# Spreading the latent RMSNorm scales across partitions, split into staged half-steps of the ordered main loop

A Trainium2 kernel in Tile, reviewed for correctness before it was run.

## The reference

~~~python
import math
import jax, jax.numpy as jnp
from jax import lax
import numpy as np
D_MODEL = 2048
BATCH = 1
SEQ = 1024
DEPTH = 1
MEM_LEN = 256
EPS = 1e-6
Q_BLOCK = 128
NEG_BIG = 1e9
MLA_HEADS = 8
MLA_NOPE = 128
MLA_ROPE = 64
MLA_V = 128
MLA_Q_RANK = 512
MLA_KV_RANK = 512
ROPE_THETA = 10000.0
NSA_HEADS = 4
NSA_DK = 192
NSA_DV = 128
CMP_LEN = 32
CMP_STRIDE = 16
SLC_LEN = 64
SLC_TOPN = 16
WIN = 512
MEM_HEADS = 4
MEM_DH = 128
MLA_WIDTH = MLA_HEADS * MLA_V
NSA_WIDTH = NSA_HEADS * NSA_DV
MEM_WIDTH = MEM_HEADS * MEM_DH
MIX_WIDTH = MLA_WIDTH + NSA_WIDTH + MEM_WIDTH
IN_SPLITS = (
    MLA_Q_RANK, MLA_KV_RANK, MLA_ROPE, MLA_WIDTH,
    NSA_HEADS * NSA_DK, NSA_DK, NSA_DV, NSA_DK, NSA_DV,
    NSA_DK, NSA_DV, 3 * NSA_HEADS, NSA_WIDTH,
    MEM_WIDTH, MEM_WIDTH,
)
D_IN = sum(IN_SPLITS)
kernel_name = "hybrid_mla_nsa_memory_block"
def rmsnorm(x, g):
    xf = x.astype(jnp.float32)
    y = xf * lax.rsqrt(jnp.mean(xf * xf, axis=-1, keepdims=True) + EPS)
    return (y * g.astype(jnp.float32)).astype(x.dtype)
def masked_softmax(s, mask):
    s = jnp.where(mask, s.astype(jnp.float32), -1e30)
    m = jnp.max(s, axis=-1, keepdims=True)
    p = jnp.exp(s - m) * mask
    return p / (jnp.sum(p, axis=-1, keepdims=True) + 1e-20)
def alibi_slopes(n):
    return 2.0 ** (-8.0 * jnp.arange(1, n + 1, dtype=jnp.float32) / n)
def apply_rope(x, cos, sin):
    x1, x2 = jnp.split(x.astype(jnp.float32), 2, axis=-1)
    return jnp.concatenate([x1 * cos - x2 * sin, x1 * sin + x2 * cos], axis=-1).astype(x.dtype)
def to_blocks(a):
    b, s = a.shape[:2]
    return jnp.moveaxis(a.reshape(b, s // Q_BLOCK, Q_BLOCK, *a.shape[2:]), 1, 0)
def from_blocks(a):
    a = jnp.moveaxis(a, 0, 1)
    return a.reshape(a.shape[0], -1, *a.shape[3:])
def mla_mixer(c_q, c_kv, k_rope, cos, sin, q_norm_g, w_uq, kv_norm_g, w_ukv):
    b, s, _ = c_q.shape
    q = (rmsnorm(c_q, q_norm_g) @ w_uq).reshape(b, s, MLA_HEADS, MLA_NOPE + MLA_ROPE)
    q = jnp.concatenate([q[..., :MLA_NOPE],
                         apply_rope(q[..., MLA_NOPE:], cos[:, None], sin[:, None])], axis=-1)
    kv = (rmsnorm(c_kv, kv_norm_g) @ w_ukv).reshape(b, s, MLA_HEADS, MLA_NOPE + MLA_V)
    k_pe = apply_rope(k_rope, cos, sin)
    k = jnp.concatenate([kv[..., :MLA_NOPE],
                         jnp.broadcast_to(k_pe[:, :, None], (b, s, MLA_HEADS, MLA_ROPE))], axis=-1)
    v = kv[..., MLA_NOPE:]
    scale = (MLA_NOPE + MLA_ROPE) ** -0.5
    kpos = jnp.arange(s)
    def block(args):
        qb, i = args
        qpos = i * Q_BLOCK + jnp.arange(Q_BLOCK)
        sc = jnp.einsum('bqhd,bkhd->bhqk', qb, k, preferred_element_type=jnp.float32) * scale
        p = masked_softmax(sc, kpos[None, :] <= qpos[:, None])
        return jnp.einsum('bhqk,bkhd->bqhd', p.astype(v.dtype), v)
    o = lax.map(block, (to_blocks(q), jnp.arange(s // Q_BLOCK)))
    return from_blocks(o).reshape(b, s, MLA_WIDTH)
def compress(a, pe, w1, w2):
    b, s, d = a.shape
    ch = a.reshape(b, s // CMP_STRIDE, CMP_STRIDE, d)
    blocks = jnp.concatenate([ch[:, :-1], ch[:, 1:]], axis=2) + pe
    return jax.nn.silu(blocks.reshape(b, -1, CMP_LEN * d) @ w1) @ w2
def nsa_mixer(q, k_c, v_c, k_s, v_s, k_w, v_w, gate_logits,
              cmp_pe_k, cmp_pe_v, cmp_w1k, cmp_w2k, cmp_w1v, cmp_w2v):
    b, s, _ = q.shape
    q = q.reshape(b, s, NSA_HEADS, NSA_DK)
    gates = jax.nn.sigmoid(gate_logits.astype(jnp.float32)).reshape(b, s, NSA_HEADS, 3)
    scale = NSA_DK ** -0.5
    slopes = alibi_slopes(NSA_HEADS)[None, :, None, None]
    k_cmp = compress(k_c, cmp_pe_k, cmp_w1k, cmp_w2k)
    v_cmp = compress(v_c, cmp_pe_v, cmp_w1v, cmp_w2v)
    n_c = k_cmp.shape[1]
    c_start = jnp.arange(n_c) * CMP_STRIDE
    cmp_end = c_start + CMP_LEN - 1
    cmp_pos = c_start.astype(jnp.float32) + (CMP_LEN - 1) / 2.0
    n_s = s // SLC_LEN
    top_n = min(SLC_TOPN, n_s)
    k_blk = k_s.reshape(b, n_s, SLC_LEN, NSA_DK)
    v_blk = v_s.reshape(b, n_s, SLC_LEN, NSA_DV)
    s_start = jnp.arange(n_s) * SLC_LEN
    overlap = ((c_start[:, None] < s_start[None, :] + SLC_LEN) &
               (c_start[:, None] + CMP_LEN > s_start[None, :])).astype(jnp.float32)
    j = jnp.arange(n_s)
    k_wp = jnp.pad(k_w, ((0, 0), (WIN, 0), (0, 0)))
    v_wp = jnp.pad(v_w, ((0, 0), (WIN, 0), (0, 0)))
    def block(args):
        qb, gb, i = args
        t = i * Q_BLOCK + jnp.arange(Q_BLOCK)
        tf = t.astype(jnp.float32)
        sc = jnp.einsum('bqhd,bnd->bhqn', qb, k_cmp, preferred_element_type=jnp.float32) * scale
        sc = sc - slopes * (tf[:, None] - cmp_pos[None, :])
        p_cmp = masked_softmax(sc, cmp_end[None, :] <= t[:, None])
        o_cmp = jnp.einsum('bhqn,bnd->bqhd', p_cmp.astype(v_cmp.dtype), v_cmp)
        imp = jnp.einsum('bhqn,nm->bqm', p_cmp, overlap)
        cur = t // SLC_LEN
        forced = (j[None, :] == 0) | (j[None, :] == cur[:, None]) | (j[None, :] == cur[:, None] - 1)
        imp = jnp.where(forced, NEG_BIG, imp)
        imp = jnp.where(j[None, :] > cur[:, None], -NEG_BIG, imp)
        _, idx = lax.top_k(imp, top_n)
        ks = jax.vmap(lambda kb, ix: kb[ix])(k_blk, idx)
        vs = jax.vmap(lambda vb, ix: vb[ix])(v_blk, idx).reshape(b, Q_BLOCK, top_n * SLC_LEN, NSA_DV)
        spos = (idx[..., None] * SLC_LEN + jnp.arange(SLC_LEN)).reshape(b, Q_BLOCK, top_n * SLC_LEN)
        ss = jnp.einsum('bqhd,bqnld->bhqnl', qb, ks, preferred_element_type=jnp.float32)
        ss = ss.reshape(b, NSA_HEADS, Q_BLOCK, top_n * SLC_LEN) * scale
        ss = ss - slopes * (tf[None, None, :, None] - spos[:, None].astype(jnp.float32))
        p_s = masked_softmax(ss, (spos <= t[None, :, None])[:, None])
        o_slc = jnp.einsum('bhqk,bqkd->bqhd', p_s.astype(vs.dtype), vs)
        kw = lax.dynamic_slice_in_dim(k_wp, i * Q_BLOCK, WIN + Q_BLOCK, axis=1)
        vw = lax.dynamic_slice_in_dim(v_wp, i * Q_BLOCK, WIN + Q_BLOCK, axis=1)
        wpos = i * Q_BLOCK - WIN + jnp.arange(WIN + Q_BLOCK)
        rel = t[:, None] - wpos[None, :]
        sw = jnp.einsum('bqhd,bkd->bhqk', qb, kw, preferred_element_type=jnp.float32) * scale
        sw = sw - slopes * rel.astype(jnp.float32)
        p_w = masked_softmax(sw, (rel >= 0) & (rel < WIN) & (wpos[None, :] >= 0))
        o_win = jnp.einsum('bhqk,bkd->bqhd', p_w.astype(vw.dtype), vw)
        o = gb[..., 0:1] * o_cmp + gb[..., 1:2] * o_slc + gb[..., 2:3] * o_win
        return o.astype(qb.dtype)
    o = lax.map(block, (to_blocks(q), to_blocks(gates), jnp.arange(s // Q_BLOCK)))
    return from_blocks(o).reshape(b, s, NSA_WIDTH)
def memory_mixer(q, mem, mem_norm_g, w_mem_kv):
    b, s, _ = q.shape
    q = q.reshape(b, s, MEM_HEADS, MEM_DH)
    kv = (rmsnorm(mem, mem_norm_g) @ w_mem_kv).reshape(b, mem.shape[1], 2, MEM_HEADS, MEM_DH)
    k, v = kv[:, :, 0], kv[:, :, 1]
    sc = jnp.einsum('bshd,bmhd->bhsm', q, k, preferred_element_type=jnp.float32) * MEM_DH ** -0.5
    p = jax.nn.softmax(sc, axis=-1)
    return jnp.einsum('bhsm,bmhd->bshd', p.astype(v.dtype), v).reshape(b, s, MEM_WIDTH)
def hybrid_layer(x, mem, cos, sin, norm_g, w_in, q_norm_g, w_uq, kv_norm_g, w_ukv,
                 cmp_pe_k, cmp_pe_v, cmp_w1k, cmp_w2k, cmp_w1v, cmp_w2v,
                 mem_norm_g, w_mem_kv, w_out):
    h = rmsnorm(x, norm_g) @ w_in
    offsets = np.cumsum(IN_SPLITS)[:-1].tolist()
    (c_q, c_kv, k_rope, z_mla, q_nsa, k_c, v_c, k_s, v_s, k_w, v_w, g_nsa, z_nsa,
     q_mem, z_mem) = jnp.split(h, offsets, axis=-1)
    o_mla = mla_mixer(c_q, c_kv, k_rope, cos, sin, q_norm_g, w_uq, kv_norm_g, w_ukv) * jax.nn.silu(z_mla)
    o_nsa = nsa_mixer(q_nsa, k_c, v_c, k_s, v_s, k_w, v_w, g_nsa,
                      cmp_pe_k, cmp_pe_v, cmp_w1k, cmp_w2k, cmp_w1v, cmp_w2v) * jax.nn.silu(z_nsa)
    o_mem = memory_mixer(q_mem, mem, mem_norm_g, w_mem_kv) * jax.nn.silu(z_mem)
    o = jnp.concatenate([o_mla, o_nsa, o_mem], axis=-1) @ w_out
    return x + o.astype(x.dtype)
def setup_inputs(seed: int = 0) -> dict:
    key = jax.random.key(seed)
    ks = jax.random.split(key, 20)
    def nrm(k, shape, scale):
        return jax.random.normal(k, shape, jnp.float32) * scale
    def gain(k, shape):
        return 1.0 + 0.01 * jax.random.normal(k, shape, jnp.float32)
    return {
        "x": nrm(ks[0], (BATCH, SEQ, D_MODEL), 1.0),
        "mem": nrm(ks[1], (BATCH, MEM_LEN, D_MODEL), 1.0),
        "norm_g": gain(ks[2], (DEPTH, D_MODEL)),
        "w_in": nrm(ks[3], (DEPTH, D_MODEL, D_IN), D_MODEL ** -0.5),
        "q_norm_g": gain(ks[4], (DEPTH, MLA_Q_RANK)),
        "w_uq": nrm(ks[5], (DEPTH, MLA_Q_RANK, MLA_HEADS * (MLA_NOPE + MLA_ROPE)), MLA_Q_RANK ** -0.5),
        "kv_norm_g": gain(ks[6], (DEPTH, MLA_KV_RANK)),
        "w_ukv": nrm(ks[7], (DEPTH, MLA_KV_RANK, MLA_HEADS * (MLA_NOPE + MLA_V)), MLA_KV_RANK ** -0.5),
        "cmp_pe_k": nrm(ks[8], (DEPTH, CMP_LEN, NSA_DK), 0.02),
        "cmp_pe_v": nrm(ks[9], (DEPTH, CMP_LEN, NSA_DV), 0.02),
        "cmp_w1k": nrm(ks[10], (DEPTH, CMP_LEN * NSA_DK, NSA_DK), (CMP_LEN * NSA_DK) ** -0.5),
        "cmp_w2k": nrm(ks[11], (DEPTH, NSA_DK, NSA_DK), NSA_DK ** -0.5),
        "cmp_w1v": nrm(ks[12], (DEPTH, CMP_LEN * NSA_DV, NSA_DV), (CMP_LEN * NSA_DV) ** -0.5),
        "cmp_w2v": nrm(ks[13], (DEPTH, NSA_DV, NSA_DV), NSA_DV ** -0.5),
        "mem_norm_g": gain(ks[14], (DEPTH, D_MODEL)),
        "w_mem_kv": nrm(ks[15], (DEPTH, D_MODEL, 2 * MEM_WIDTH), D_MODEL ** -0.5),
        "w_out": nrm(ks[16], (DEPTH, MIX_WIDTH, D_MODEL), MIX_WIDTH ** -0.5),
        "final_norm_g": gain(ks[17], (D_MODEL,)),
    }
def reference(x, mem, norm_g, w_in, q_norm_g, w_uq, kv_norm_g, w_ukv,
              cmp_pe_k, cmp_pe_v, cmp_w1k, cmp_w2k, cmp_w1v, cmp_w2v,
              mem_norm_g, w_mem_kv, w_out, final_norm_g):
    s = x.shape[1]
    pos = jnp.arange(s, dtype=jnp.float32)
    inv_freq = ROPE_THETA ** (-jnp.arange(0, MLA_ROPE, 2, dtype=jnp.float32) / MLA_ROPE)
    ang = pos[:, None] * inv_freq[None, :]
    cos, sin = jnp.cos(ang), jnp.sin(ang)
    for l in range(DEPTH):
        x = hybrid_layer(x, mem, cos, sin, norm_g[l], w_in[l], q_norm_g[l], w_uq[l],
                         kv_norm_g[l], w_ukv[l], cmp_pe_k[l], cmp_pe_v[l], cmp_w1k[l],
                         cmp_w2k[l], cmp_w1v[l], cmp_w2v[l], mem_norm_g[l], w_mem_kv[l], w_out[l])
    return rmsnorm(x, final_norm_g)
_drawn_inputs = setup_inputs
def setup_inputs(seed=0):
    import zlib
    import numpy as np
    out = dict(_drawn_inputs(seed))
    spreads = {}
    factors = {'norm_g': 8.0,
     'q_norm_g': 8.0,
     'kv_norm_g': 8.0,
     'cmp_pe_k': 8.0,
     'cmp_pe_v': 64.0,
     'cmp_w1k': 4.211,
     'cmp_w2k': 4.26,
     'mem_norm_g': 8.0,
     'final_norm_g': 31.896}
    for name, (base, spread) in spreads.items():
        noise = np.random.default_rng([zlib.crc32(name.encode()), seed]).standard_normal(out[name].shape)
        drawn = base * np.exp(spread * noise) if base else spread * noise
        out[name] = __import__('jax').numpy.asarray(drawn.astype(out[name].dtype))
    for name, factor in factors.items():
        out[name] = (out[name] * factor).astype(out[name].dtype)
    return out
~~~

## The kernel before

This version passed the check below.

Parts that the change does not touch are left out, as marked.

~~~python
from contextlib import ExitStack
import concourse.bass as bass
from concourse import mybir
from concourse._compat import with_exitstack
F32 = mybir.dt.float32
F32R = mybir.dt.float32r
AF = mybir.ActivationFunctionType
ALU = mybir.AluOpType
AX = mybir.AxisListType
P = 128
SEQ = 1024
DM = 2048
KT = DM // P
NQ = SEQ // P
EPS = 1e-6
BIG = 1e30
QS_MLA = 192.0 ** -0.5
QS_NSA = 192.0 ** -0.5
QS_MEM = 128.0 ** -0.5
SLOPES = [2.0 ** (-2.0 * (h + 1)) for h in range(4)]
KW = 1088
T_CQ = 0
T_CKV = 4
T_KCR = 8
T_KC = 9
T_VC = 10
T_KS = 11
T_KW = 12
T_KSW = 13
T_QM = 14
T_4 = 18
T_4R = 22
T_ZMLA = 24
T_ZNSA = 32
T_ZMEM = 36
N_TILES = 40
# ... lines 37 to 42 left out
def hybrid_block_kernel(ctx: ExitStack, tc, a, out):
    nc = tc.nc
    V, S, G, PE = nc.vector, nc.scalar, nc.gpsimd, nc.tensor
    cst = ctx.enter_context(tc.tile_pool(name="cst", bufs=1))
    sb = ctx.enter_context(tc.tile_pool(name="sb", bufs=1))
    ps = ctx.enter_context(tc.tile_pool(name="ps", bufs=1, space=bass.MemoryType.PSUM))
    dr = ctx.enter_context(tc.tile_pool(name="dr", bufs=1, space=bass.MemoryType.DRAM))
    uid = [0]
    def nm(s):
        uid[0] += 1
        return f"{s}_{uid[0]}"
    def big(dt=F32R):
        return sb.tile([P, 2048], dt, tag="big", bufs=16, name=nm("big"))
    def slot(dt=F32R):
        return sb.tile([P, KW], dt, tag="wh", bufs=8, name=nm("wh"))
    def whl():
        return slot()[:, :1024], slot()[:, :1024]
    def wraw():
        return sb.tile([P, 1024], F32, tag="wraw", bufs=3, name=nm("wraw"))
    def work(dt=F32):
        return sb.tile([P, 1024], dt, tag="work", bufs=4, name=nm("work"))
    def rs(dt=F32R):
        return sb.tile([P, 1024], dt, tag="rs", bufs=2, name=nm("rs"))
    def small():
        return sb.tile([P, 32], F32, tag="st", bufs=8, name=nm("st"))
    def psS():
        return ps.tile([P, 512], F32, tag="S", bufs=4, name=nm("S"))
    def psT():
        return ps.tile([P, 512], F32, tag="T", bufs=2, name=nm("T"))
    def psO():
        return ps.tile([P, 512], F32, tag="O", bufs=2, name=nm("O"))
    def psJ():
        return ps.tile([P, 512], F32, tag="O", bufs=2, name=nm("J"))
    def load(dst, src):
        nc.sync.dma_start(dst, src)
    def store(dst, src):
        nc.sync.dma_start(dst, src)
    def f(ap):
# ... lines 81 to 86 left out
    def split(hi, lo, src, scale=None):
        if scale is None:
            S.activation(hi, src, AF.Copy)
        else:
            S.activation(hi, src, AF.Copy, scale=scale)
        lo_of(lo, src, hi, scale)
    def mm3(dst, sh, sl, mh, ml, start, stop, shared=False):
        PE.matmul(dst, sh, mh, start=start, stop=False, skip_group_check=shared)
        PE.matmul(dst, sh, ml, start=False, stop=False, skip_group_check=shared)
        PE.matmul(dst, sl, mh, start=False, stop=stop, skip_group_check=shared)
    def rsqrt(dst, v, s, dim):
        V.tensor_scalar(v, v, 1.0 / dim, EPS, op0=ALU.mult, op1=ALU.add)
# ... lines 99 to 104 left out
    def const(name, shape, dt=F32):
        t = cst.tile(shape, dt, tag=name, name=name)
        load(t, a[name])
        return t
    def dram(name, shape):
        return dr.tile(shape, F32, name=name)
# ... lines 111 to 113 left out
    cd = [dram(f"c{j}", [P, SEQ]) for j in range(8)]
    rd = [dram(f"r{j}", [P, SEQ]) for j in range(2)]
    cs_d = [dram(f"cs{j}", [P, 2048]) for j in range(8)]
    kcrd = dram("kcr", [P, SEQ])
# ... lines 118 to 134 left out
    zd = [dram(f"z{j}", [P, SEQ]) for j in range(16)]
    ogT = [dram(f"og{j}", [P, SEQ]) for j in range(16)]
    def keep_split(o, dst, scale=None):
        t = big()
        split(t[:, :1024], t[:, 1024:], o, scale)
        store(dst[0], f(t[:, :1024]))
        store(dst[1], f(t[:, 1024:]))
    units = [(T_KCR, T_KC), (T_VC, T_KS), (0, 1), (2, 3), (4, 5), (6, 7), (T_QM, T_QM + 1), (T_QM + 2, T_QM + 3),
             (T_ZMEM, T_ZMEM + 1), (T_ZMEM + 2, T_ZMEM + 3), (T_KW, T_KSW), (T_4, T_4 + 1), (T_4 + 2, T_4 + 3),
             (T_4R, T_4R + 1)] + [(T_ZNSA + j, T_ZNSA + j + 1) for j in (0, 2)] + [(T_ZMLA + j, T_ZMLA + j + 1) for j in (0, 2, 4, 6)]
    NU = len(units)
    XH, XL = {}, {}
# ... lines 147 to 151 left out
    rcol = cst.tile([P, NQ], F32, name="rcol")
    gates = cst.tile([P, NQ, 12], F32, name="gates")
    def col_rsqrt(col, sq, n, dim, t=None):
        t = t or psT()
        for i in range(n):
            PE.matmul(t[:, 2 * i:2 * i + 2], sq[:, i * P:(i + 1) * P], ones[:, :2], start=True, stop=True)
        rsqrt(col, t[:, :2 * n].rearrange("p (i t) -> p i t", t=2)[:, :, 0], small()[:, :n], dim)
    def spread(dst, col, n, bank=None):
        for i0 in range(0, n, 4):
            t = (bank or psT)()
            m = min(4, n - i0)
            for j in range(i0, i0 + m, 2):
                dg = sb.tile([P, 256], F32, tag="og", bufs=2, name=nm("dg"))
                for i in (j, j + 1):
                    d = dg[:, (i - j) * P:(i - j) * P + P]
                    V.tensor_scalar(d, ident, col[:, i:i + 1], None, op0=ALU.mult)
                    PE.matmul(t[:, (i - i0) * P:(i - i0 + 1) * P], ones, d, start=True, stop=True)
            S.activation(dst[:, i0 * P:(i0 + m) * P], t[:, :m * P], AF.Copy)
    macc = sb.tile([P, 256], F32, tag="z", bufs=2, name="macc")
    mst = {"w": {}, "raw": {}}
    def mem_in(c):
# ... lines 173 to 179 left out
        for t in range(4):
# ... lines 181 to 183 left out
            else:
                sq = sb.tile([P, 256], F32, tag="og", bufs=2, name=nm("sq"))
# ... lines 186 to 191 left out
    def kv_prep(n):
        if n not in mst["raw"]:
            kv_raw(n, work())
        wr = mst["raw"].pop(n)
        wh, wl = whl()
        split(wh, wl, wr)
        mst["w"][n] = wh, wl
    def kv_mm(k):
        mh, ml = mst["m"]
        wh, wl = mst["w"].pop(k)
        q = slice((k % 4) * 256, (k % 4) * 256 + 256)
        for h in range(4):
            mm3(kps[h], wh[:, h * P:h * P + P], wl[:, h * P:h * P + P], mh[:, q], ml[:, q],
                k == 0 and h % 2 == 0, k == 15, True)
        for i in range(2):
            o = (k % 4) * 256 + i * P
            mm3(vps[i], mh[:, o:o + P], ml[:, o:o + P], wh[:, 512:], wl[:, 512:], k == 0, k == 15)
    rmc = small()
    def mem_spread():
        mst["R"] = sb.tile([P, 256], F32, tag="z", bufs=2, name="Rm")
        spread(mst["R"], rmc, 2, psS)
    def keep_slots(o, dst):
        hi, lo = whl()
        split(hi, lo, o)
        store(dst[:, :1024], f(hi))
        store(dst[:, 1024:], f(lo))
    def k_keep():
        km_ = slot(F32)[:, :1024]
# ... lines 220 to 247 left out
    TX = {}
# ... lines 249 to 254 left out
    tx = rs(F32)
    nat = [t[:, :268] for t in (psS(), psS(), psS(), psS(), psT(), psT(), psO(), psJ())]
    scaled = []
    for c in range(8):
# ... lines 259 to 262 left out
        for k in (2 * c, 2 * c + 1):
# ... lines 264 to 274 left out
            if k == 0:
                for h in hs:
                    load(xr[:, h], a["xT"][k][:, h])
                mg = const("mg", [P, KT])
                ones = const("ones", [P, P])
                ident = const("ident", [P, P])
            else:
                load(xr, a["xT"][k])
# ... lines 283 to 293 left out
            if scaled:
                S.activation(scaled[0][0], scaled[0][0], AF.Copy, scale=scaled.pop(0)[1])
            if k < 8:
                scaled.append((xr, g))
# ... lines 298 to 306 left out
            o = 268 * (k % 2)
            for i in range(NQ):
                hi, lo = parts[i // 4]
                r = slice((i % 4) * P, (i % 4) * P + P)
                mm3(nat[i], hi[:, r], lo[:, r], wh[:, o:o + 268], wl[:, o:o + 268], k == 0, k == KT - 1)
    vw = [work(), work()]
    for i in (0, 4, 1, 5, 2, 6, 3, 7):
        d = vw[i // 4][:, (i % 4) * 256:(i % 4) * 256 + 256]
        if i < 4:
            S.activation(d, nat[i][:, :256], AF.Copy)
            S.activation(gates[:, i, :], nat[i][:, 256:], AF.Copy)
        else:
            V.tensor_copy(d, nat[i][:, :256])
            V.tensor_copy(gates[:, i, :], nat[i][:, 256:])
    def nat_out(n):
# ... lines 322 to 328 left out
        for b, dst in enumerate((vsd, vwd)):
            for o, t in ((0, hi), (1024, lo)):
                store(dst[:, o + 4 * n * P:o + 4 * (n + 1) * P].rearrange("p (i c) -> p i c", c=P), f(t[:, :, b * P:b * P + P]))
    kb_ = [psO(), psJ()]
    kps = [kb_[h // 2][:, (h % 2) * 256:(h % 2) * 256 + 256] for h in range(4)]
    vps = [psT(), psT()]
    mask = const("mask", [P, 512])
    qg = const("qg", [P, 4])
# ... lines 337 to 348 left out
    def pos_rows():
        t = slot()
        S.activation(t[:64], rows["in"][:64, :KW], AF.Copy)
        store(posd, f(t[:64]))
    def ali_rows(n):
        b = big()
        for h in (n, n + 1):
            t = b[:64, (h % 2) * 1024:(h % 2) * 1024 + 1024]
            S.activation(t, rows["in2"][:64, :1024], AF.Copy, scale=SLOPES[h])
            store(alid[h], f(t))
    cmp_ = {}
    def cmp_small():
        t = sb.tile([P, 256], F32, tag="z", bufs=2, name="cin")
# ... lines 362 to 364 left out
        cmp_["hid"] = sb.tile([P, 256], F32, tag="z", bufs=2, name="hid")
    def deint(o, key, pe):
        hi = sb.tile([P, KW], F32R, tag="wh", bufs=8, name=nm("dh"))
        lo = sb.tile([P, KW], F32R, tag="wh", bufs=8, name=nm("dl"))
# ... lines 369 to 401 left out
    def kc_prep(c):
        wr = kraw.pop(c)
        cmp_["w"] = wh, wl = whl()
        split(wh[:, :768], wl[:, :768], wr)
# ... lines 406 to 412 left out
    def pre(y, o, n, width):
        t_ = psO()
        for t in range(2):
            PE.matmul(t_[:n, :64], y[:66, t * width + o:t * width + o + n], cmp_["sel"][:, t * 64:t * 64 + 64],
                      start=t == 0, stop=t == 1)
        return t_[:n, :64]
    def kc_mid():
        yk = cmp_["y"] = stage()
        S.activation(yk[:66, :384], cmp_["Yk"][:66, :384], AF.Copy)
    def kc_mid2():
        yk = cmp_["y"]
        S.activation(cmp_["hid"][:, :64], pre(yk, 0, 128, 192), AF.Silu)
        S.activation(cmp_["hid"][:64, 64:128], pre(yk, 128, 64, 192), AF.Silu)
    def w2_load():
        cmp_["w2"] = stage()
        load(cmp_["w2"][:, :640], a["w2"])
    def kc_end():
        w2 = cmp_["w2"]
        o = slot()
        t3 = psO()
        PE.matmul(t3[:, :64], w2[:, :128], cmp_["hid"][:, :64], start=True, stop=False)
        PE.matmul(t3[:, :64], w2[:64, 256:384], cmp_["hid"][:64, 64:128], start=False, stop=True)
        split(o[:, :64], o[:, 64:128], t3[:, :64])
        t4 = psO()
        PE.matmul(t4[:, :64], w2[:, 128:256], cmp_["hid"][:, :64], start=True, stop=False)
        PE.matmul(t4[:, :64], w2[:64, 384:512], cmp_["hid"][:64, 64:128], start=False, stop=True)
        split(o[:, 128:192], o[:, 192:256], t4[:, :64])
        store(kcd, f(o[:, :256]))
    def vc_start():
        deint(cmp_["in"], "v", cmp_["pes"][:, 64:96])
        cmp_["Yv"] = psJ()
    def vc_load(c):
        kraw["v"] = wraw()
        load(kraw["v"], a["w1v"][c])
    def vc_prep(c):
        wr = kraw.pop("v")
        cmp_["w"] = wh, wl = whl()
        split(wh, wl, wr)
    def vc_chunk(c):
        wh, wl = cmp_["w"]
        dh, dl = cmp_["v"]
        for t in range(4):
            k = 4 * c + t
            mm3(cmp_["Yv"][:66, :256], dh[:, k, :], dl[:, k, :], wh[:, t * 256:t * 256 + 256],
                wl[:, t * 256:t * 256 + 256], k == 0, k == 15)
    def vc_mid():
        yv = cmp_["y"] = stage()
        S.activation(yv[:66, :256], cmp_["Yv"][:66, :256], AF.Copy)
    def vc_mid2():
        yv = cmp_["y"]
        S.activation(cmp_["hid"][:, 128:192], pre(yv, 0, 128, 128), AF.Silu)
    vcd = dram("vc", [P, 256])
    def vc_end():
        w2 = cmp_["w2"]
        t5 = psO()
        PE.matmul(t5[:64, :128], cmp_["hid"][:, 128:192], w2[:, 512:640], start=True, stop=True)
        o = slot()
        G.memset(f(o[:, :256]), 0.0)
        split(o[:64, :128], o[:64, 128:256], t5[:64, :128])
        store(vcd, f(o[:, :256]))
    cacc = {}
    def c_sum(j, o):
        g = j // 4
        if j % 4 == 0:
            cacc[g] = rs(F32)
            S.activation(cacc[g], o, AF.Square)
        else:
            t = slot(F32)[:, :1024]
            S.activation(t, o, AF.Square)
            V.tensor_tensor(cacc[g], cacc[g], t, op=ALU.add)
    ccol = {}
    def c_col(g):
        ccol[g] = small()
        col_rsqrt(ccol[g][:, :NQ], cacc[g], NQ, 512)
    def c_spread(g):
        spread(cacc[g], ccol[g], NQ)
        store(rd[g], cacc[g])
    def c_load(j):
        t = big(F32)
        load(t[:, :1024], cd[j])
        load(t[:, 1024:], rd[j // 4])
        cmp_["c"] = t
    def c_scale(j):
        t, r = cmp_["c"][:, :1024], cmp_["c"][:, 1024:]
        V.scalar_tensor_tensor(t, t, (qg if j < 4 else kvg)[:, j % 4:j % 4 + 1], r, op0=ALU.mult, op1=ALU.mult)
        keep_split(t, (cs_d[j][:, :1024], cs_d[j][:, 1024:]))
    def k_load():
        t = big(F32)
        ka, kb_ = t[:, :1024], t[:, 1024:]
        x1, x2 = kcrd[64:96], kcrd[96:128]
        for g in range(4):
            load(ka[32 * g:32 * g + 32], x1 if g % 2 == 0 else x2)
            load(kb_[32 * g:32 * g + 32], x2 if g % 2 == 0 else x1)
        c, s = [slot(F32)[:, :1024] for _ in range(2)]
        load(c, a["kcos"])
        load(s, a["ksin"])
        cmp_["rope"] = ka, kb_, c, s
    def k_rope():
        ka, kb_, c, s = cmp_["rope"]
        V.tensor_tensor(ka, ka, c, op=ALU.mult)
        V.tensor_tensor(kb_, kb_, s, op=ALU.mult)
        V.tensor_tensor(ka, ka, kb_, op=ALU.add)
        keep_split(ka, (kped[:, :1024], kped[:, 1024:]))
    def flush(oj, p, O):
        z = sb.tile([P, 256], F32, tag="z", bufs=2, name=nm("z"))[:, :256]
        load(z, zd[oj][:, p * 256:p * 256 + 256])
        og = sb.tile([P, 256], F32, tag="og", bufs=2, name=nm("og"))
        V.tensor_tensor(og, O, z, op=ALU.mult)
        store(ogT[oj][:, p * 256:p * 256 + 256], og)
    def expo(dst, src, m, s):
        S.activation(dst, src, AF.Exp, bias=m, scale=-1.0, accum_out=s)
    mem = {}
    def mem_start(h):
        qh, ql = whl()
        load(f(qh), qmd[h][:, :1024])
        load(f(ql), qmd[h][:, 1024:])
        kv = rs()
        load(f(kv[:, :512]).rearrange("p (t c) -> p t c", t=2), kmd.rearrange("p (t x) -> p t x", t=2)[:, :, h * 256:h * 256 + 256])
        for o in range(2):
            load(f(kv[:, 512 + 256 * o:768 + 256 * o]).rearrange("p (k c) -> p k c", k=2),
                 vmd.rearrange("p (t k x) -> p t k x", t=2, k=2)[:, o, :, h * P:h * P + P])
        mem[h] = (qh, ql, kv)
    def mem_scores(h, p):
        qh, ql, kv = mem[h]
        A = psJ()
        for t in range(2):
            c = (2 * p + t) * P
            mm3(A[:, t * 256:t * 256 + 256], qh[:, c:c + P], ql[:, c:c + P], kv[:, :256], kv[:, 256:512], True, True)
        st = small()
        V.tensor_reduce(st[:, 0:2], A.rearrange("p (t c) -> p t c", t=2), axis=AX.X, op=ALU.min)
        Pt = slot(F32)[:, :512]
        for t in range(2):
            expo(Pt[:, t * 256:t * 256 + 256], A[:, t * 256:t * 256 + 256], st[:, t:t + 1], st[:, 2 + t:3 + t])
        mem["P"] = Pt, st
    def mem_scale():
        Pt, st = mem["P"]
        V.reciprocal(st[:, 4:6], st[:, 2:4])
        for t in range(2):
            V.tensor_scalar(Pt[:, t * 256:t * 256 + 256], Pt[:, t * 256:t * 256 + 256], st[:, 4 + t:5 + t], None, op0=ALU.mult)
    def mem_turn():
        Pt = mem["P"][0]
        T = psT()
        for t in range(2):
            for kt in range(2):
                o = kt * 256 + t * P
                PE.transpose(T[:, o:o + P], Pt[:, t * 256 + kt * P:t * 256 + kt * P + P], ident)
        hl = slot()[:, :1024]
        split(hl[:, :512], hl[:, 512:], T)
        mem["hl"] = hl
    def mem_values(h, p):
        kv, hl = mem[h][2], mem["hl"]
        O = psO()
# ... lines 565 to 569 left out
    A11, A21, A12, A22 = [slice(512 * n, 512 * n + 512) for n in range(4)]
    def normed(t, k, half):
        o = slice(half * 1024, half * 1024 + 1024)
        V.scalar_tensor_tensor(t[:, o], t[:, o], ng[:, k:k + 1], mst["Rx"], op0=ALU.mult, op1=ALU.mult)
    W = {}
    def wprep(g):
# ... lines 576 to 578 left out
        X = tx[:, hs[u % 2]]
        E = V if u < 2 else G
# ... lines 581 to 593 left out
    def product(g):
# ... lines 595 to 597 left out
        if first:
            banks[b] = psS()
        w = W.pop(g)
        for q in range(4):
            o, m = slice(q * P, q * P + P), slice(q * 512, q * 512 + 512)
# ... lines 603 to 606 left out
    def evac(g, B):
# ... lines 608 to 613 left out
        if s == 0:
            S.activation(C21, B, AF.Copy)
        elif s == 1:
            V.tensor_tensor(C12, C21, B, op=ALU.add)
        elif s == 2:
            S.activation(C11, B, AF.Copy)
        elif s == 3:
            V.tensor_tensor(C21, C21, B, op=ALU.add)
# ... lines 622 to 631 left out
    def post(u, n):
        p, uu = divmod(u, NU)
        o, j = outs[u][n], units[uu][n]
        if not p:
            V.tensor_tensor(o, o, mst["Rx"], op=ALU.mult)
            store(c0d[uu][:, n * 1024:(n + 1) * 1024], o)
        elif j >= T_ZMLA:
            S.activation(o, o, AF.Silu)
            store(zd[j - T_ZMLA], o)
        elif j < 8:
            store(cd[j], o)
            c_sum(j, o)
        elif j == T_KCR:
            store(kcrd, o)
        elif j in (T_KC, T_VC):
            key = "kc" if j == T_KC else "vc"
            cmp_[key] = dram(key + "raw", [P, SEQ])
            store(cmp_[key], o)
        elif j in (T_KSW, T_4R, T_4R + 1):
            dst = (kswh, kswl) if j == T_KSW else (qrh[j - T_4R], qrl[j - T_4R])
# ... lines 652 to 658 left out
    def r_col():
        col_rsqrt(rcol, acc, NQ, DM, psS())
    def r_spread():
        mst["Rx"] = rs(F32)
        spread(mst["Rx"], rcol, NQ, psS)
    def kv_raws(*ns):
        t = big(F32)
# ... lines 666 to 699 left out
    def x_keep(q, s, place):
        store(xd[s][:, q * 512:q * 512 + 512], xs[q][:, place])
    def x_sum1(q):
        t = xs[q]
# ... lines 704 to 713 left out
        V.tensor_tensor(t[:, A12], t[:, A12], t[:, A11], op=ALU.subtract)
        x_keep(q, 6, A12)
        V.tensor_tensor(t[:, A22], t[:, A22], t[:, A11], op=ALU.subtract)
        x_keep(q, 3, A22)
    for q in Q4:
        u = 4 + 3 * q
        at(u, 0, lambda q=q: x_in(q))
        at(u, 4, lambda q=q: x_norm(q, 0))
        at(u, 6, lambda q=q: x_norm(q, 1))
        at(u + 1, 2, lambda q=q: x_sum1(q))
        at(u + 1, 4, lambda q=q: x_sum2(q))
        at(u + 1, 6, lambda q=q: x_sum34(q))
    tw = {}
    def t_load(k):
        tw["b"] = [slot(F32)[:, :1024] for _ in range(4)]
        for n, t in enumerate(tw["b"]):
            load(t, a["w_o"][k + 8 * (n // 2)][:, (n % 2) * 1024:(n % 2) * 1024 + 1024])
    def t_sum(k, n):
        b11, b12, b21, b22 = tw["b"]
        if n == 0:
            V.tensor_tensor(b11, b12, b11, op=ALU.subtract)
            store(td[0][k], b11)
        elif n == 1:
            V.tensor_tensor(b12, b22, b12, op=ALU.subtract)
            store(td[2][k], b12)
        elif n == 2:
            V.tensor_tensor(b22, b22, b11, op=ALU.subtract)
            store(td[1][k], b22)
        else:
            V.tensor_tensor(b21, b21, b22, op=ALU.subtract)
            store(td[3][k], b21)
    for k in range(8):
        g = 28 + 13 * k
        at(g // 7, g % 7, lambda k=k: t_load(k))
        for n in range(4):
            x = g + 5 + n
            at(x // 7, x % 7, lambda k=k, n=n: t_sum(k, n))
    xn = []
    def next_in():
        s = len(xn)
        if s < 7:
            t = big(F32)
            load(t, xd[s])
            xn.append(t)
    def next_enc(s):
        x_tile(s)
        for o in (slice(0, 1024), slice(1024, 2048)):
            split(XH[s][:, o], XL[s][:, o], xn[s][:, o])
        next_in()
    u0 = NU
    at(u0 - 1, 0, next_in, next_in)
    ne = lambda s: lambda: next_enc(s)
    for s, (u, t) in enumerate(((-1, 2), (-1, 4), (-1, 6), (0, 0), (0, 2), (0, 3), (0, 4))):
        at(u0 + u, t, ne(s))
    at(u0 + 1, 3, cmp_small)
    at(u0 + 1, 5, k_load)
    at(u0 + 2, 1, k_rope)
    at(u0 + 2, 3, lambda: in_load("kc"))
    at(u0 + 3, 0, kc_start)
    for c in range(12):
        x = 7 * (u0 + 3) + 2 + 2 * c
        at(x // 7, x % 7, lambda c=c: kc_chunk(c))
        at((x - 1) // 7, (x - 1) % 7, lambda c=c: kc_prep(c))
        if c % 2 == 0:
            at((x - 4) // 7, (x - 4) % 7, lambda c=c: kc_load(c))
        if c == 6:
            at((x - 1) // 7, (x - 1) % 7, kc_rest_load)
        if c == 7:
            at(x // 7, x % 7, kc_rest)
    at(u0 + 4, 5, lambda: c_col(0))
    at(u0 + 4, 6, lambda: c_spread(0))
    at(u0 + 6, 4, w2_load)
    at(u0 + 6, 5, kc_mid)
    at(u0 + 6, 6, kc_mid2, lambda: in_load("vc"), lambda: c_col(1))
    at(u0 + 7, 0, lambda: c_spread(1))
    at(u0 + 7, 1, kc_end)
    at(u0 + 7, 0, lambda: vc_load(0))
    at(u0 + 7, 2, vc_start, lambda: vc_prep(0))
    at(u0 + 7, 3, lambda: vc_chunk(0), lambda: vc_load(1))
    at(u0 + 7, 5, lambda: vc_prep(1))
    at(u0 + 7, 6, lambda: vc_chunk(1), lambda: vc_load(2))
    at(u0 + 8, 1, lambda: vc_prep(2))
    at(u0 + 8, 2, lambda: vc_chunk(2), lambda: vc_load(3))
    at(u0 + 8, 4, lambda: vc_prep(3))
    at(u0 + 8, 5, lambda: vc_chunk(3))
    at(u0 + 8, 6, vc_mid)
    at(u0 + 9, 0, vc_mid2)
    at(u0 + 9, 2, vc_end)
    for j, (u, t) in enumerate(((9, 2), (9, 6), (10, 3), (15, 1), (15, 5), (16, 2), (16, 6), (17, 3))):
        at(u0 + u, t, lambda j=j: c_load(j))
        x = 7 * (u0 + u) + t + 3
        at(x // 7, x % 7, lambda j=j: c_scale(j))
    for h in range(4):
        g = 64 + 18 * h
        at(u0 + (g - 4) // 7, (g - 4) % 7, lambda h=h: mem_start(h))
        for p in range(4):
            x = g + 3 * p
            for d, fn in ((0, lambda h=h, p=p: mem_scores(h, p)), (1, mem_scale), (3, mem_turn), (5, lambda h=h, p=p: mem_values(h, p))):
                at(u0 + (x + d) // 7, (x + d) % 7, fn)
    nsa = {}
    ul = 2 * NU - 1
    at(ul - 1, 4, lambda: nsa.update(q=nsa_q(0)))
    at(ul, 0, lambda: nsa_keys())
    at(ul, 1, lambda: nsa_window())
    at(ul, 3, lambda: nsa_aux())
    at(ul, 4, lambda: nsa_values_in())
    at(ul, 6, lambda: nsa_masks())
    def nsa_q(h):
        q = big()
        load(f(q), qnd[h])
        qr = big()
        q1, q2 = qr[:, :1024], qr[:, 1024:]
        g, r0 = h // 2, 64 * (h % 2)
        load(f(q1[:64]), qrh[g][r0:r0 + 64])
        load(f(q1[64:]), qrl[g][r0:r0 + 64])
        load(f(q2[:64]), qrh[g][r0:r0 + 64])
        load(f(q2[64:]), alid[h])
        return (q[:, :1024], q[:, 1024:]), q1, q2
    def nsa_window():
        kw = big()
        nsa["kwm"] = (kw[:, :1024], kw[:, 1024:])
        load(f(kw), kwd)
        kw = big()
        kw1, kw2 = nsa["kw"] = kw[:, :1024], kw[:, 1024:]
        for r0 in (0, 64):
            load(f(kw1[r0:r0 + 64]), kswh[64:])
        load(f(kw2[:64]), kswl[64:])
        load(f(kw2[64:]), posd[:, 64:])
    def nsa_values_in():
        nsa["vs"], nsa["vw"] = big(), big()
        load(f(nsa["vs"]), vsd)
        load(f(nsa["vw"]), vwd)
    def nsa_keys():
        kh, kl, k1, k2 = [slot() for _ in range(4)]
        nsa["ks"] = (kh, kl), k1, k2
        load(f(kh[:, :64]), kcd[:, :64])
        load(f(kl[:, :64]), kcd[:, 64:128])
        load(f(k1[:, :64]), kcd[:, 128:192])
        load(f(k2[:64, :64]), kcd[:64, 192:])
        load(f(kh[:, 64:]), ksd[:, :1024])
        load(f(kl[:, 64:]), ksd[:, 1024:])
        for r0 in (0, 64):
            load(f(k1[r0:r0 + 64, 64:]), kswh[:64])
        load(f(k2[:64, 64:]), kswl[:64])
        load(f(k2[64:]), posd)
# ... lines 859 to 864 left out
    def nsa_masks():
        S.activation(nsa["aux"][:, 256:832], nsa["in"][:, :576], AF.Copy)
    raw_load(0, 1)
    ready = 0
    ordered = ctx.enter_context(ExitStack())
    for g in range(14 * NU):
        u, s = divmod(g, 7)
        if g == 14:
            ordered.enter_context(tc.manual_schedule(engines={x.engine for x in (PE, V, S, G)}))
        while ready < 14 * NU and ready <= g + (1 if u == 0 else 2 if u == 1 or NU + 3 <= u <= NU + 8 else 3):
            wprep(ready)
            ready += 1
        evac(g, product(g))
        if u > 0 and s in ((0, 1) if u <= NU else (2, 4)):
            post(u - 1, 0 if s in (0, 2) else 1)
        for fn in side.pop((u, s), []):
            fn()
    post(2 * NU - 1, 0)
# ... lines 883 to 891 left out
    def scores(d, qm, q1, q2, km, k1, k2, c, k0, n):
        PE.matmul(d, qm[0][:, c:c + P], km[0][:, k0:k0 + n], start=True, stop=False)
        PE.matmul(d, qm[0][:, c:c + P], km[1][:, k0:k0 + n], start=False, stop=False)
        PE.matmul(d, qm[1][:, c:c + P], km[0][:, k0:k0 + n], start=False, stop=False)
        PE.matmul(d, q1[:, c:c + P], k1[:, k0:k0 + n], start=False, stop=False)
        PE.matmul(d, q2[:, c:c + P], k2[:, k0:k0 + n], start=False, stop=True)
    def low(r, n, diag, wmask, m, tmp):
        init = 3e38
# ... lines 900 to 909 left out
    def softmax(st, brs, scaler, first=0):
        n = len(brs)
        two = []
        for j, (br, Pt, wm, gate) in enumerate(brs):
# ... lines 914 to 922 left out
            (r, k0, w) = br[1]
            low(r, w, True, False, m1, tmp)
            V.tensor_tensor(M, m0, m1, op=ALU.min)
            expo(Pt[:, k0:k0 + w], r, M, st[:, j:j + 1])
# ... lines 927 to 935 left out
        for j, (br, Pt, wm, gate) in enumerate(brs):
            for x, (r, k0, w) in enumerate(br):
# ... lines 938 to 942 left out
                if e == "A":
                    c = rc[:, j:j + 1]
                    if gate is not None or x < len(br) - 1:
                        c = st[:, 24 + 2 * j + x:25 + 2 * j + x]
                        G.tensor_tensor(c, rc[:, j:j + 1], by, op=ALU.mult)
                    S.activation(p, p, AF.Copy, scale=c)
                else:
                    (V if e == "V" else G).tensor_scalar(p, p, rc[:, j:j + 1], by, op0=ALU.mult, op1=ALU.mult)
    turns = [0]
    def turn_bank():
        turns[0] += 1
        return psO() if not cq and turns[0] % 2 == 0 else psT()
    def transposes(blocks, pts, half):
        i = 0
        while i < len(blocks):
# ... lines 958 to 961 left out
            T = turn_bank()
            for t in range(n):
                PE.transpose(T[:, t * P:t * P + P], blocks[i + t][1], ident)
            hi, lo = pts[s0 // 4][:2]
            o = s0 % 4
            src = T[:, :n * P].rearrange("p (b c) -> p b c", c=P)
            dh = hi.rearrange("p (b c) -> p b c", c=256)[:, o:o + n, half * P:half * P + P]
            dl = lo.rearrange("p (b c) -> p b c", c=256)[:, o:o + n, half * P:half * P + P]
            split(dh, dl, src)
            i += n
    def zero_block(t, slot, n, half):
        d = f(t).rearrange("p (t b c) -> p t b c", t=2, c=256)[:, :, slot % 4:slot % 4 + n, half * P:half * P + P]
        G.memset(d, 0.0)
    def nsa_scores(h, q, i):
# ... lines 976 to 980 left out
        if i == 7:
            cs = [(0, 512), (512, 512)]
            A = psS()
            scores(A[:, :64], qm, q1, q2, ksm, ks1, ks2, c, 0, 64)
            C = A[:, :64]
# ... lines 986 to 989 left out
        for k0, w in cs:
            A = psS()
            if k0 == 0 and i < 7:
                n = max(256, w + 64)
                scores(A[:, :n], qm, q1, q2, ksm, ks1, ks2, c, 0, n)
                C = A[:, :64]
# ... lines 996 to 1001 left out
        for k0, w, wc in chunks((i + 1 - kb) * P):
            A = psS()
# ... lines 1004 to 1039 left out
    def nsa_values(h, p, pt):
        slots = nsa_slots(p)
        O = psO()
# ... lines 1043 to 1054 left out
    def drain(q):
        if q:
            q.pop(0)()
    def turn_of(i, do_turn, do_values):
        def go():
# ... lines 1060 to 1083 left out
    def rope_pieces():
        ws, tab, cur = {}, {}, {}
        def piece(n, g, t):
# ... lines 1087 to 1095 left out
            J = psJ()
            for k in range(4):
                o = t * 512 + k * P
                mm3(J, wh[:, o:o + P], wl[:, o:o + P], cq[k][:, n * 512:(n + 1) * 512],
                    cq[k][:, 1024 + n * 512:1536 + n * 512], k == 0, k == 3)
            S.activation(x[:, t * 512:t * 512 + 512], J, AF.Copy)
            if t == 1:
                lo, hi = slice(0, 512), slice(512, 1024)
# ... lines 1104 to 1109 left out
                for hh in range(4):
                    d = roped[4 * g + hh]
                    store(d[:32, n * 512:(n + 1) * 512], u[32 * hh:32 * hh + 32, lo])
                    store(d[32:, n * 512:(n + 1) * 512], x[32 * hh:32 * hh + 32, lo])
        return [lambda n=n, g=g, t=t: piece(n, g, t) for n in range(2) for g in range(2) for t in range(2)]
    class Head:
        pass
    def lat_pieces(h, prev):
        d = Head()
        vp = []
        if h % 2 == 0:
            vw = []
            def vpiece(i2):
# ... lines 1123 to 1126 left out
                J = psJ()
# ... lines 1128 to 1137 left out
        def qkpiece(s, n):
            if not qk:
                qk.extend(latw(a["w_qk"][h]))
                raw = both(roped[h])
                d.q1 = rs()
                S.activation(d.q1, raw, AF.Copy)
                lo_of(d.q1[64:], raw[64:], d.q1[64:])
            if n == 0:
# ... lines 1146 to 1152 left out
            J = psJ()
# ... lines 1154 to 1177 left out
    def mla_scores(d, i):
# ... lines 1179 to 1181 left out
        for k0, w, wc in chunks((i + 1) * P):
            A = psS()
# ... lines 1184 to 1187 left out
    def mla_turn(i, Pt):
        half = i % 2
        if half == 0:
            pts[:] = [whl() for _ in range((i + 5) // 4)]
            for t in pts[(i + 1) // 4]:
                o = ((i + 1) % 4) * 256
                G.memset(f(t[:, o:o + P]), 0.0)
        transposes([(j, Pt[:, j * P:j * P + P]) for j in range(i + 1)], pts, half)
        return list(pts)
    def mla_values(h, d, p, pt):
        ns = 2 * p + 2
        O = psO()
# ... lines 1200 to 1207 left out
    NT = 56
# ... lines 1209 to 1214 left out
    def w_prep(t):
        wr, b = wrw.pop(t), big()
        split(b[:, :1024], b[:, 1024:], wr)
        wsp[t] = b
    def a_load(t):
        p, k = divmod(t, 8)
        srcs = ([(k, 0)], [(k + 8, 0)], [(k, 1), (k + 8, 1), (k, 0)], [(k, 0), (k, 1)], [], [(k + 8, 0)], [(k + 8, 1)])[p]
        places = []
        for n, (j, half) in enumerate(srcs):
            if n % 2 == 0:
                b = work()
            places.append(b[:, (n % 2) * 512:(n % 2) * 512 + 512])
            load(places[-1], ogT[korder[j]][:, half * 512:half * 512 + 512])
        araw[t] = places
    def a_prep(t, dst=None):
        p, k = divmod(t, 8)
        r = araw.pop(t)
        if p == 2 and k % 4 == 0:
            S1t.append(big(F32))
# ... lines 1234 to 1261 left out
    d, own = lat_pieces(0, None)
    own.pop("q0")()
    own.pop("q1")()
    drain(values)
    drain(turn)
# ... lines 1267 to 1270 left out
    for x in list(own):
        own.pop(x)()
    LATE = ["q1", "k1", "v1", "v2", "v3", "", "", ""]
    NEXT = ["", "", "", "", "", "q0", "k0", "v0"]
    for h in range(8):
        nd, nown = lat_pieces(h + 1, d) if h < 7 else (None, {})
        for i in range(8):
            Pt = mla_scores(d, i)
            for q, names in ((own, LATE[i]), (nown, NEXT[i])):
                for x in names.split():
                    if x in q:
                        q.pop(x)()
            drain(values)
            drain(turn)
# ... lines 1285 to 1293 left out
    ordered = ctx.enter_context(ExitStack())
    ordered.enter_context(tc.manual_schedule(engines={x.engine for x in (PE, V, S, G)}))
    Y = [None] * 8
    stats = [small(), small()]
    L_, H_ = slice(0, 1024), slice(1024, 2048)
# ... lines 1299 to 1320 left out
    def scaled_out(row, r, c, on_act=False):
        y = Y[row][:, c]
        if on_act:
            S.activation(y, y, AF.Copy, scale=r)
        else:
            V.scalar_tensor_tensor(y, y, r, gf[:, c], op0=ALU.mult, op1=ALU.mult)
        store(out[row * P:(row + 1) * P, c], y)
    banks_ = []
    def obank(i, j):
# ... lines 1330 to 1334 left out
    def oevac(p, i, j):
        B = obank(i, j)
        lo_, hi_ = slice(j * 512, j * 512 + 512), slice(1024 + j * 512, 1536 + j * 512)
        if p == 0:
            S.activation(Y[i + 4][:, lo_], B, AF.Copy)
        elif p == 1:
            V.tensor_tensor(Y[i][:, lo_], Y[i][:, lo_], B, op=ALU.add)
# ... lines 1342 to 1350 left out
    def xadd(row, c):
        t = xin.pop((row, c.start))
        V.tensor_tensor(Y[row][:, c], Y[row][:, c], t, op=ALU.add)
    def xin_load(row, c):
# ... lines 1355 to 1381 left out
    LAST = 4
# ... lines 1383 to 1387 left out
    for t in range(NT):
# ... lines 1389 to 1395 left out
        if k == 0 and p in (0, 2, 4, 6):
            banks_[:] = [psS() for _ in range(4)] + [psT(), psT(), psO(), psJ()]
        first, shared = k == 0 and p in (0, 2, 4, 6), p in (1, 3, 5)
        if p < 6 or k < LAST:
# ... lines 1400 to 1412 left out
    for i in range(4):
# ... lines 1414 to 1420 left out
        r = inverse(row, 3)
        scaled_out(row, r, H_, True)
        scaled_out(row, r, L_)
    ordered.close()
def _prep(inp):
    import numpy as np
    c = np.ascontiguousarray
    A = {k: np.asarray(v) for k, v in inp.items()}
# ... lines 1429 to 1484 left out
    f32 = np.float32
    r["ident"] = np.eye(128, dtype=f32)
    r["ones"] = np.ones((128, 128), f32)
    r["mask"] = np.zeros((128, 512), f32)
    r["mask"][:, :128] = np.where(i[None, :] <= i[:, None], f32(BIG), f32(0))
# ... lines 1490 to 1512 left out
def kernel(**inputs):
    import concourse.bacc as _bacc
    import concourse.tile as _tile
    from concourse import mybir as _mybir
    from concourse.bass_utils import run_bass_kernel_spmd as _run
    nc = _bacc.Bacc("TRN2", target_bir_lowering=False, num_devices=1)
    arrays = {f"in_{k}": v for k, v in _prep(inputs).items()}
    aps = {k[3:]: nc.dram_tensor(k, v.shape, _mybir.dt.from_np(v.dtype), kind="ExternalInput").ap() for k, v in arrays.items()}
    out = nc.dram_tensor("out", (1024, 2048), F32, kind="ExternalOutput").ap()
# ... lines 1522 to 1526 left out
~~~

## The change

The broadcast of the reciprocal norms for the two MLA latents used to run as one burst of diagonal builds, matmuls and copies in a single step of the main loop. The change splits it. `c_diag` builds four diagonal blocks on the vector engine in one step, and `c_spread` in a later step multiplies them by `ones` with two 256-column matmuls and evacuates 512 columns. PE should then find its operands ready instead of waiting on the vector engine inside one step, and half as many matmuls are issued. The second half's diagonals are prepared at the end of the first half's spread.

~~~diff
--- before.py
+++ after.py
@@ -483,11 +483,23 @@
     ccol = {}
     def c_col(g):
         ccol[g] = small()
         col_rsqrt(ccol[g][:, :NQ], cacc[g], NQ, 512)
-    def c_spread(g):
-        spread(cacc[g], ccol[g], NQ)
-        store(rd[g], cacc[g])
+    dgs = {}
+    def c_diag(g, half):
+        for j in (4 * half, 4 * half + 2):
+            dg = dgs[j] = sb.tile([P, 256], F32, tag="og", bufs=2, name=nm("dg"))
+            for i in (j, j + 1):
+                V.tensor_scalar(dg[:, (i - j) * P:(i - j) * P + P], ident, ccol[g][:, i:i + 1], None, op0=ALU.mult)
+    def c_spread(g, half):
+        t = psT()
+        for j in (4 * half, 4 * half + 2):
+            PE.matmul(t[:, (j % 4) * P:(j % 4) * P + 256], ones, dgs.pop(j), start=True, stop=True)
+        S.activation(cacc[g][:, half * 512:half * 512 + 512], t, AF.Copy)
+        if half:
+            store(rd[g], cacc[g])
+        else:
+            c_diag(g, 1)
     def c_load(j):
         t = big(F32)
         load(t[:, :1024], cd[j])
         load(t[:, 1024:], rd[j // 4])
@@ -780,13 +792,17 @@
             at((x - 1) // 7, (x - 1) % 7, kc_rest_load)
         if c == 7:
             at(x // 7, x % 7, kc_rest)
     at(u0 + 4, 5, lambda: c_col(0))
-    at(u0 + 4, 6, lambda: c_spread(0))
+    at(u0 + 4, 6, lambda: c_diag(0, 0))
+    at(u0 + 5, 0, lambda: c_spread(0, 0))
+    at(u0 + 5, 1, lambda: c_spread(0, 1))
     at(u0 + 6, 4, w2_load)
     at(u0 + 6, 5, kc_mid)
     at(u0 + 6, 6, kc_mid2, lambda: in_load("vc"), lambda: c_col(1))
-    at(u0 + 7, 0, lambda: c_spread(1))
+    at(u0 + 7, 0, lambda: c_diag(1, 0))
+    at(u0 + 7, 2, lambda: c_spread(1, 0))
+    at(u0 + 7, 4, lambda: c_spread(1, 1))
     at(u0 + 7, 1, kc_end)
     at(u0 + 7, 0, lambda: vc_load(0))
     at(u0 + 7, 2, vc_start, lambda: vc_prep(0))
     at(u0 + 7, 3, lambda: vc_chunk(0), lambda: vc_load(1))
~~~

## The check

The check is the build for the chip, then a run in the instruction-level simulator with its race detector on. The run must end, and the outputs must be finite and agree with the reference within bounds. The ways it can end:

A. it passes
B. a data race: two accesses to the same memory (SBUF, PSUM or DRAM) that nothing orders, a PSUM bank conflict among them
C. a semaphore race: a wait that different increments can meet, or an increment or clear that is not ordered with a wait and can change what the wait sees
D. deadlock or hang: instructions wait on each other for ever, whether the build finds the cycle, the simulator stops, or the run times out
E. NaN or inf turns up in an output or on the way
F. wrong values: finite, but they differ from the reference by more than the check allows
G. a read of memory that was never written or still holds another tile's data, or an access out of bounds
H. the build refuses the kernel: no space, an operand or instruction that the hardware rules do not allow, or a check of the builder such as low-precision accumulation
I. the chip stops the program with an error

## The review, before the run

The riskiest point is the `og` tag, which has two slots. The old `spread` consumed each `dg` at once. Now `c_diag` holds both slots across loop steps. Inside `manual_schedule`, any other `og` write between a `c_diag` and its matmuls would make the writing engine wait for a later PE instruction.

**`og` windows.** With `u0 = NU = 20`, the windows for g=0 are (u0+4,6) to (u0+5,0), then to (u0+5,1). For g=1 they are (u0+7,0) to (u0+7,2), then to (u0+7,4).
- Visible `og` users are `sq` in `mem_in`, `dg` in `spread`, and `flush`. The first two belong to the memory and x-norm preparation of the first pass.
- The first `mem_scores` is at g=64, which is (u0+9,1). `mem_values`, and so any `flush`, comes five steps later at (u0+9,6).
- `kc_end` at (u0+7,1) and `vc_chunk(0)` at (u0+7,3) use no `og`. `deint` at (u0+7,2) opens with two `wh` tiles, but its tail is left out. An `og` temporary there would close a cycle through `vc_chunk(0)`. Its data is 1024 columns wide and `og` holds 256, so that is unlikely.

**Reuse inside the pair.** `c_spread(g, 0)` issues both matmuls before it calls `c_diag(g, 1)`. The new V writes therefore wait on earlier PE reads, and there is no cycle. The `dgs` keys are 0,2 then 4,6, and each is popped before it is written again.

**`rs` slots (two).** `tx` appears to hold one slot. `cacc[0]` is complete after `post` at (u0+4,4), and `c_col(0)` runs at step 5. The store of `cacc[0]` now comes at (u0+5,1). `cacc[1]` is first written by the post of j=4 at (u0+5,2), because posts run at `s in (2, 4)`. S waits there for a DMA whose producer is earlier on S, which is a stall and not a deadlock. `cacc[1]` completes at (u0+6,4), `c_col(1)` is at (u0+6,6), and its store is at (u0+7,4). `mem_start(0)` takes its `rs` tile at (u0+8,4).

**PSUM.** `c_col` and each `c_spread` take one `T` bank in turn. With two banks, the third tile waits on the accesses in `rsqrt` or on an earlier S copy. `mem_turn` starts at (u0+9,4). The two matmuls write columns 0–255 and 256–511 of one 2 KiB bank. Both are closed groups with `start=True, stop=True`. The PSUM page of the Trainium skill says a starting matmul clears the bank's written-bits but not its data, so the first result survives, as it did with four matmuls before.

**Shapes and values.** `ones` is 128×128 and `dg` is 128×256 fp32, below the 512-column limit. `(j % 4) * P` gives 0 and 256 in both halves, and the destination is `half * 512`. Each column still sums one diagonal entry against ones, so values are unchanged. Both halves of `dg` are written before the matmul, so nothing unwritten is read. Tiles are already passed whole as operands elsewhere.

**`cacc` overwrite.** `c_col` reads all of `cacc[g]` before the first half is overwritten, on tracked dependencies. The second half is written before the store. No `c_sum` touches that group in between.

**`ccol`.** `small()` has eight slots. The longer lifetime ends at (u0+7,2), before `mem_scores` draws from the tag.

**`rd` readers.** `c_load(0)` is at (u0+9,2), and the first read of `rd[1]` is at (u0+15,5). Both follow the stores, and the DRAM dependency is tracked.

**Side-table order.** `c_spread(1, 0)` is registered at (u0+7,2) ahead of `vc_start`, and it depends on nothing there.

The place that deserves the least trust is the simultaneous hold of both `og` slots across steps whose helpers are partly left out.

A 0.89, B 0.01, C 0.01, D 0.05, E 0.005, F 0.015, G 0.01, H 0.01, I 0.00

Forecast: A

## The result

The version passed the check. It also gave the right result on a Trainium2 chip.

## Why

No earlier try or part run of the changed version is shown. The pass shows that the version holds, and the reasons below are read from the code.

**By the printed lines, the `rs` slots are the tightest place.** The tag has two slots (`bufs=2`). `tx = rs(F32)` holds one for as long as `wprep` reads it. `mst["Rx"]` had the other, and its last visible reader is the first-pass `post`. The two latents' `cacc` tiles then share that slot in turn.

`cacc[1]` is first written by S in `S.activation(cacc[g], o, AF.Square)`, in the post of j=4 at (u0+5, 2). That write needs `cacc[0]` released, and so waits for `store(rd[g], cacc[g])`. The store needs S's copy of the second half, issued by `c_spread(0, 1)` at (u0+5, 1). Holder first, waiter second: the copy is earlier on S than the Square, so S only waits for a DMA.

The margin is one step. Inside a step, `post` runs before `side.pop((u, s), [])`. Had `c_spread(0, 1)` been put at (u0+5, 2) or later, the Square would stand first on S. It would wait for a store whose producing copy stands behind it on the same ordered engine, which is a cycle (not run). This and the hand-over above assume that `tx` still holds the other slot; the rest of `wprep` is left out.

**The `og` slots.** `c_diag` takes both and keeps them across steps. In code order the V writes of `c_diag(0, 0)` are at (u0+4, 6) and the PE reads at (u0+5, 0). `c_diag(g, 1)` comes after both matmuls inside `c_spread(g, 0)`. Its V writes therefore wait for PE instructions already issued, whose operands V wrote earlier. The other visible users are the memory and norm preparation, taken to be over by then (the steps are left out), and `flush`, whose calls are left out too and of which the first is taken to be in `mem_values` at (u0+9, 6). The last read of a diagonal is at (u0+7, 4). A new `og` user between a `c_diag` and its matmuls would have to wait for them. It would close a cycle if PE, before those matmuls, needed that user's result or anything behind it on the same ordered engine (not run).

**PSUM.** `c_col` and the two `c_spread` calls take `T` banks in turn. The third tile waits for the accesses of `rsqrt`, of which a V instruction is printed and the rest is left out; all are issued in the `c_col` step. Within a bank the two matmuls write columns 0–255 and 256–511. `(j % 4) * P` gives 0 and 256 for j = 0, 2 and again for 4, 6. With `j * P` the second half would start at column 512, outside the tile.

**Numbers.** Each output column is still `ones` times one diagonal entry. One matmul now covers two diagonals side by side, so no sum changes. `c_col` reads all of `cacc[g]` before the first half is overwritten. `if half:` keeps the store behind the second copy. A store after the first half would have sent raw sums of squares for columns 512–1023 (not run).

**Readers of `rd`.** `c_load(0)` is at (u0+9, 2) and the first load of `rd[1]` at (u0+15, 5). Both follow their stores, at (u0+5, 1) and (u0+7, 4).

**Not settled.** Parts of `wprep`, `deint` and `post` are left out, so the slot census covers only what is printed. The pass rules out a cycle there but does not show which other tiles share these tags. No timing is given, so whether the split removes the PE wait is open.

## On a chip

A simulator pass leaves open the real engine timing. The PSUM page of the Trainium skill says that overlapping access by two engines to one bank and quadrant is reported as an error and can give wrong data, and in this code the ordering between PE, V and S is what prevents it. Here the chip run also gave the right result.

## The review in hindsight

The forecast was right. The deciding step was to put waiter and holder in code order for both scarce tags. For `og` it noted that "`c_spread(g, 0)` issues both matmuls before it calls `c_diag(g, 1)`". For `rs` it noted that S waits "for a DMA whose producer is earlier on S, which is a stall and not a deadlock".

Two gaps remain. The `rs` census leaves out `mst["Rx"] = rs(F32)`, the tile that held the second slot before `cacc[0]`. Its last visible use, in the first-pass branch of `post`, closes the point as far as the printed lines go, and the change does not move it, but the review does not mention it.

It also named `og` as the place of least trust, on the fair ground that helpers between its steps are left out. By the printed lines the `rs` hand-over has the smaller margin. A `c_spread(0, 1)` one step later would fall behind the `cacc[1]` Square on S, because `post` precedes the side functions of a step. The review had both step numbers and did not say how close they were.

## What to carry to other kernels

When a burst is split over steps of an ordered loop, the tiles that stay in use between its steps live longer, which can include the destination and not only the new temporaries. For each tag, list all tiles that share its slots and place the last use of the holder and the first write of the next tile in code order on their engines. Check that everything that releases the holder is issued before the waiter; where it is not, the waiter can stand in front of the work it waits for. Check too the order of calls inside one step, since that can decide the last step at which a piece may stand.
